# A change to a kernel

A Trainium2 kernel in raw Bass. Each change is traced through the code before it is run; then its result is given, and at the end why.

## The inputs

From the reference program:

~~~python
D_MODEL = 1024
BATCH = 1
SEQ = 4096
DEPTH = 1
DEC_BATCH = 8
DEC_SEQ = 8
PAST_LEN = 1024
PAGE_SIZE = 128
HEAD_DIM = 64
ROT_DIM = HEAD_DIM // 4
ROPE_THETA = 500000.0
EPS = 1e-6
A_HEADS = 6
A_KV_HEADS = 2
DILATED_PATTERNS = ((128, 1), (512, 4), (2048, 16))
WIN_MAX = max(w for w, _ in DILATED_PATTERNS)
B_HEADS = 6
B_KV_HEADS = 2
IDX_HEADS = 8
IDX_DIM = 64
TOPK_MAX = 256
Q_BLOCK = 128
C_HEADS = 4
MEM_LEN = 256
A_Q = A_HEADS * HEAD_DIM
A_KV = A_KV_HEADS * HEAD_DIM
B_Q = B_HEADS * HEAD_DIM
B_KV = B_KV_HEADS * HEAD_DIM
C_Q = C_HEADS * HEAD_DIM
MIX_WIDTH = A_Q + B_Q + C_Q
SPLIT_SIZES = (A_Q, A_KV, A_KV, A_Q, B_Q, B_KV, B_KV, IDX_HEADS * IDX_DIM, IDX_DIM, IDX_HEADS, B_Q, C_Q, C_Q)
SPLIT_POINTS = tuple(int(v) for v in np.cumsum(SPLIT_SIZES)[:-1])
IN_WIDTH = sum(SPLIT_SIZES)
kernel_name = 'hymba_dilated_dsa_memory_step'
_drawn_inputs = setup_inputs
def setup_inputs(seed: int = 0) -> dict:
    key = jax.random.key(seed)
    ks = jax.random.split(key, 20)
    f32 = jnp.float32
    n_pages = PAST_LEN // PAGE_SIZE
    n_phys = (DEC_BATCH * n_pages * 5) // 4
    lw = min(WIN_MAX, PAST_LEN)
    nrm = lambda k, shape, scale=1.0: jax.random.normal(k, shape, f32) * scale
    page_table = jax.random.permutation(ks[10], n_phys)[: DEC_BATCH * n_pages].reshape(DEC_BATCH, n_pages).astype(jnp.int32)
    return {
        'x_prompt': nrm(ks[0], (BATCH, SEQ, D_MODEL)),
        'x_sample': nrm(ks[1], (DEC_BATCH, DEC_SEQ, D_MODEL)),
        'mem_prompt': nrm(ks[2], (BATCH, MEM_LEN, D_MODEL)),
        'cache_win_k': nrm(ks[3], (DEPTH, DEC_BATCH, lw, A_KV_HEADS, HEAD_DIM)),
        'cache_win_v': nrm(ks[4], (DEPTH, DEC_BATCH, lw, A_KV_HEADS, HEAD_DIM)),
        'cache_dsa_k': nrm(ks[5], (DEPTH, n_phys, PAGE_SIZE, B_KV_HEADS, HEAD_DIM)),
        'cache_dsa_v': nrm(ks[6], (DEPTH, n_phys, PAGE_SIZE, B_KV_HEADS, HEAD_DIM)),
        'cache_idx_k': nrm(ks[7], (DEPTH, n_phys, PAGE_SIZE, IDX_DIM)),
        'cache_mem_k': nrm(ks[8], (DEPTH, DEC_BATCH, MEM_LEN, C_HEADS, HEAD_DIM)),
        'cache_mem_v': nrm(ks[9], (DEPTH, DEC_BATCH, MEM_LEN, C_HEADS, HEAD_DIM)),
        'page_table': page_table,
        'g_in': 1.0 + nrm(ks[11], (DEPTH, D_MODEL), 0.01),
        'w_in': nrm(ks[12], (DEPTH, D_MODEL, IN_WIDTH), D_MODEL ** -0.5),
        'w_out': nrm(ks[13], (DEPTH, MIX_WIDTH, D_MODEL), MIX_WIDTH ** -0.5),
        'g_mem': 1.0 + nrm(ks[14], (DEPTH, D_MODEL), 0.01),
        'w_mem_kv': nrm(ks[15], (DEPTH, D_MODEL, 2 * C_Q), D_MODEL ** -0.5),
        'g_final': 1.0 + nrm(ks[16], (D_MODEL,), 0.01),
    }
def setup_inputs(seed=0):
    import zlib
    import numpy as np
    out = dict(_drawn_inputs(seed))
    spreads = {}
    factors = {'g_in': 5.516, 'g_mem': 5.765, 'g_final': 5.715}
    for name, (base, spread) in spreads.items():
        noise = np.random.default_rng([zlib.crc32(name.encode()), seed]).standard_normal(out[name].shape)
        drawn = base * np.exp(spread * noise) if base else spread * noise
        out[name] = __import__('jax').numpy.asarray(drawn.astype(out[name].dtype))
    for name, factor in factors.items():
        out[name] = (out[name] * factor).astype(out[name].dtype)
    return out
~~~

## The kernel

This version passes the check below. Parts that the changes do not touch are left out, as marked.

~~~python
import math
from contextlib import ExitStack
import numpy as np
import concourse.bass as bass
from concourse import mybir
F32 = mybir.dt.float32
BF16 = mybir.dt.bfloat16
U16 = mybir.dt.uint16
I32 = mybir.dt.int32
ALU = mybir.AluOpType
ACT = mybir.ActivationFunctionType
AX = mybir.AxisListType
P = 128
D = 1024
SEQ = 4096
NT = SEQ // P
# ... lines 17 to 22 left out
HD = 64
MEM = 256
EPS = 1e-6
TOPK = 256
# ... lines 27 to 29 left out
NEG = -1.0e30
FAR = -3.0e38
# ... lines 32 to 40 left out
def project_tokens(nc, ins, outs, scr):
    NLAST = NT // 2
    with ExitStack() as ctx:
        def sb(name, shape, dt=F32):
            return ctx.enter_context(nc.sbuf_tensor("t_" + name, shape, dt))
        def sem(name):
            return ctx.enter_context(nc.semaphore("t_" + name))
# ... lines 48 to 63 left out
        xp = [ctx.enter_context(nc.psum_tensor(f"t_xp{i}", [P, 4, P], F32)) for i in range(2)]
        zp = [ctx.enter_context(nc.psum_tensor(f"t_zp{i}", [P, 512], F32)) for i in range(2)]
        tp = [ctx.enter_context(nc.psum_tensor(f"t_tp{i}", [P, 4, P], F32)) for i in range(2)]
        kp = [ctx.enter_context(nc.psum_tensor(f"t_kp{i}", [P, 2, P], F32)) for i in range(2)]
        const_in, rope_in = sem("const_in"), sem("rope_in")
# ... lines 69 to 361 left out
            def tile(u, p, prev, ahead):
                pe.wait_ge(xT_ready, 2 * (2 * u + p) + 2)
                for c in range(NZ):
                    if c == 2:
                        turn_z(*prev, 0, 2)
                    if c == 3:
                        turn_z(*prev, 2, 4)
                    if c == 5:
                        turn_x(*ahead)
                    chunk(u, p, c)
# ... lines 372 to 414 left out
DILATIONS = (1, 4, 16)
PW = 6 * HD + 12
# ... lines 417 to 422 left out
def attend_window(nc, ins, outs, scr):
# ... lines 424 to 434 left out
    RING = 6
    OUTS = 5
    def group_of(t):
        return max(g for g in range(GROUPS) if STARTS[g] <= t * P)
    with ExitStack() as ctx:
        def sb(name, shape, dt=F32):
            return ctx.enter_context(nc.sbuf_tensor("w_" + name, shape, dt))
        def sem(name):
            return ctx.enter_context(nc.semaphore("w_" + name))
# ... lines 444 to 449 left out
        S = sb("S", [P, RING, 2, 2 * P])
        PT = sb("PT", [P, RING, 4, P])
        o = sb("o", [P, OUTS, PW])
        linv = sb("linv", [P, 2, 4])
        SC = [[ctx.enter_context(nc.psum_tensor(f"w_SC{a}{s}", [P, 2, 2 * P], F32)) for s in range(2)]
              for a in range(2)]
        TP = [ctx.enter_context(nc.psum_tensor(f"w_TP{i}", [P, 4, P], F32)) for i in range(2)]
        OP = [ctx.enter_context(nc.psum_tensor(f"w_OP{i}", [P, 8, HD], F32)) for i in range(2)]
        const_in, c_in = sem("const_in"), sem("c_in")
        keys_in = [sem(f"keys_in{g}") for g in range(GROUPS)]
        v_in = [None, sem("v4_in"), sem("v16_in")]
        zeroed, gathered, s_ready, s_biased, exp_done, p_turned, pT_ready, pv_done, inverted, o_out = (
            sem(n) for n in ("zeroed", "gathered", "s_ready", "s_biased", "exp_done", "p_turned", "pT_ready", "pv_done",
                             "inverted", "o_out"))
# ... lines 464 to 502 left out
        def _(pool):
            def gather(which, piece):
# ... lines 505 to 509 left out
                if n <= m:
                    r, at = piece * n // m, piece * n % m
# ... lines 512 to 533 left out
        def _(pe):
# ... lines 535 to 562 left out
            def turn(u, i):
# ... lines 564 to 567 left out
                for b in units[u].blocks:
                    for s in range(2):
                        mm = pe.transpose(TP[k % 2][:, 2 * b + s, :], S[:, k % RING, s, b * P:(b + 1) * P], ident[:, :])
                mm.then_inc(p_turned, 1)
            def values(u, i):
# ... lines 573 to 576 left out
                for s in range(2):
                    for b in U.blocks:
# ... lines 579 to 585 left out
                        mm = pe.matmul(OP[u % 2][:, h, :], PT[:, k % RING, 2 * b + s, :], val,
# ... lines 587 to 612 left out
        def _(dve):
            def bias(u, i):
# ... lines 615 to 626 left out
            def pT_out(u, i):
# ... lines 628 to 632 left out
                dve.tensor_copy(PT[:, k % RING, b0:4, :], TP[k % 2][:, b0:4, :]).then_inc(pT_ready, 1)
            dve.wait_ge(const_in, 32)
# ... lines 635 to 637 left out
            for u, U in enumerate(units):
# ... lines 639 to 647 left out
                if U.kind == "C":
                    dve.wait_ge(exp_done, 2 * upto[u + 1])
                    if u >= NU - NT + 2:
                        dve.wait_ge(o_out, u - 1)
                    dve.reciprocal(linv[:, u % 2, :], o[:, u % OUTS, 390:394]).then_inc(inverted, 1)
        @block.scalar
        def _(act):
            def exps(u, i):
                U, k = units[u], upto[u] + i
                w0 = P * U.blocks[0]
                for s in range(2):
                    h = i + 3 * s if U.kind == "A" else 2 * i + s
                    act.wait_ge(s_biased, 2 * k + s + 1)
                    act.activation(S[:, k % RING, s, w0:2 * P], S[:, k % RING, s, w0:2 * P], ACT.Exp, scale=-1.0,
                                   bias=o[:, u % OUTS, 384 + h:385 + h], accum_out=o[:, u % OUTS, 390 + h:391 + h])\
                        .then_inc(exp_done, 1)
            def out(u):
                U = units[u]
                act.wait_ge(pv_done, upto[u + 1])
                if U.kind == "A":
                    act.activation(o[:, u % OUTS, 0:384], OP[u % 2][:, 0:6, :].rearrange("q h d -> q (h d)"), ACT.Copy)\
                        .then_inc(o_out, 1)
                else:
                    act.wait_ge(inverted, u - (NU - NT) + 1)
                    for h in range(4):
                        mm = act.activation(o[:, u % OUTS, h * HD:(h + 1) * HD], OP[u % 2][:, h, :], ACT.Copy,
                                            scale=linv[:, u % 2, h:h + 1])
                    mm.then_inc(o_out, 1)
            for i in range(3):
                exps(0, i)
            for u in range(NU):
                if u + 1 < NU:
                    for i in range(units[u + 1].pairs):
                        exps(u + 1, i)
# ... lines 682 to 692 stand in the diff
    return [(a, min(step, hi - a)) for a in range(lo, hi, step)]
def attend_sparse(nc, ins, outs, scr):
    HEADS = 6
    NH = NT * HEADS
    LOOK = 2
    def n_chunks(t):
        return t // 4 + 1
# ... lines 700 to 703 left out
    def tile_of(n):
        return n // HEADS
    def slots_of(n):
        qk = n_chunks(tile_of(n)) if n < NH else 0
        return max(qk, n_chunks(tile_of(n - LOOK)) if n >= LOOK else 0)
# ... lines 709 to 711 left out
    slots = {}
# ... lines 713 to 716 left out
    in_order = [at for t in sorted(slots) for at in slots[t]]
    turned = [(n - LOOK, g) if n >= LOOK and g < n_chunks(tile_of(n - LOOK)) else None for n, g in in_order]
    def turned_at(s):
        return turned[s] if 0 <= s < len(turned) else None
    def index_share(n, g):
        t = n // HEADS + 2
        if t >= NT:
            return []
        s, ns = place[n, g]
        items = index_items(t)
# ... lines 727 to 735 stand in the diff
        if not 2 <= t < NT:
            return []
        s, ns = place[n, g]
        parts = search_parts(t)
        last = len(parts) - 1
        return [part for i, part in enumerate(parts) if (i * (ns - 1) // len(parts) if i < last else ns - 1) == s]
# ... lines 742 to 744 left out
    def ends_here(n, g):
        s, ns = place[n, g]
        return 2 <= n // HEADS + 1 < NT and s == ns - 1
    first_chunk, first_exp, first_item, first_sum = [0], [0], [0], [0]
    for n in range(NH):
        first_chunk.append(first_chunk[-1] + n_chunks(tile_of(n)))
        first_exp.append(first_exp[-1] + (n_chunks(tile_of(n)) + 1) // 2)
    for t in range(NT):
        first_item.append(first_item[-1] + (8 * n_chunks(t) if t >= 2 else 0))
        first_sum.append(first_sum[-1] + (8 * ((n_chunks(t) + 1) // 2) if t >= 2 else 0))
# ... lines 755 to 761 stand in the diff
            if n < NH and g < n_chunks(tile_of(n)):
                ring["B", n, g] = len(ring_users)
                ring_users.append(("B", first_chunk[n] + g + 1))
            for t, k in index_share(n, g):
                ring["I", t, k] = len(ring_users)
                ring_users.append(("I", first_item[t] + k + 1))
            if asks_here(n, g):
                t = n // HEADS + 1
                ring["U", t] = len(ring_users)
                ring_users.append(("U", t - 1))
    with ExitStack() as ctx:
        def sb(name, shape, dt=F32):
# ... lines 774 to 780 stand in the diff
        S = sb("S", [P, 3, SEQ])
        X = sb("X", [P, 2, SEQ])
        Y = sb("Y", [P, SEQ])
        GE = Y[:, :].bitcast(BF16)[:, 0:SEQ]
        GT = Y[:, :].bitcast(BF16)[:, SEQ:2 * SEQ]
        G = GT
        bias = sb("bias", [P, SEQ], BF16)
        rank = bias[:, :].bitcast(U16)
        ties = sb("ties", [P, SEQ])
        relu = sb("relu", [P, 3, 1024])
# ... lines 791 to 800 stand in the diff
        pow2, wtab = sb("pow2", [P, SLOW_ROUNDS + 1]), sb("wtab", [P, SLOW_ROUNDS + 1])
        ranks, pick = sb("ranks", [P, 8]), sb("pick", [P, 8])
# ... lines 803 to 809 stand in the diff
        bq_in = [sem(f"bq_in{p}") for p in range(2)]
# ... lines 811 to 823 stand in the diff
            def index_queries(t):
                p = t % 2
                for a in range(2):
                    for s in range(2):
                        sp.dma_start(iq[a * HD:(a + 1) * HD, p, s:8:2, :],
# ... lines 829 to 835 left out
                                 qkT[t * P + s * HD:t * P + (s + 1) * HD, T_BQ * P:T_CQ * P]
                                 .rearrange("p (s c) -> p s c", c=P)).then_inc(bq_in[p], 16)
            def keys(g):
                rows = slice(1024 * g, 1024 * (g + 1))
                for dst, slot in ((ikT, T_IK), (bkT, T_BK)):
# ... lines 841 to 847 stand in the diff
                    page = sp.value_load(table[0:1, n * PAGES + b:n * PAGES + b + 1], min_val=0,
                                         max_val=ins["cache_idx_k"].shape[0] // PAGE - 1)
                    for name, to in (("cache_idx_k", "page_i"), ("cache_dsa_k", "page_k"), ("cache_dsa_v", "page_v")):
                        sp.dma_start(scr[to][n * PAST + b * PAGE:n * PAST + (b + 1) * PAGE, :],
                                     ins[name][bass.ds(page * PAGE, PAGE), :]).then_inc(const_in, 16)
            def store(t):
                sp.wait_ge(o_out, HEADS * (t + 1))
                sp.dma_start(scr["o"][t * P:(t + 1) * P, 384:768], o[:, t % 2, :]).then_inc(stored[t % 2], 16)
            for dst, src in ((ident, "ident"), (causal, "causal"), (signs, "signs"), (pow2, "pow2"), (ranks, "ranks")):
                sp.dma_start(dst[:, :], ins[src]).then_inc(const_in, 16)
            sp.dma_start(search[:, :, :], ins["search"]).then_inc(const_in, 16)
            sp.dma_start(ties[:, :], ins["ties"].to_broadcast([P, SEQ])).then_inc(const_in, 16)
            sp.dma_start(table[:, :], ins["page_table"]).then_inc(const_in, 16)
            keys(0)
            sp.wait_ge(cleared, 1)
# ... lines 863 to 868 left out
            for i, name in enumerate(("win_k", "win_v")):
                sp.dma_start(outs[name], scr["akv"][SEQ - 2048:SEQ, i * P:(i + 1) * P]).then_inc(keys_in[3], 16)
            for t in range(NT):
                if t + 4 < NT:
                    sp.wait_ge(s_ready, ring["I", t + 2, 8 * n_chunks(t + 2) - 1] + 1)
                    sp.wait_ge(idx_added, first_sum[t + 3])
                    index_queries(t + 4)
                if t + 2 < NT:
                    sp.wait_ge(s_ready, ring["B", HEADS * t + 5, n_chunks(t) - 1] + 1)
# ... lines 878 to 880 left out
                if 4 <= t < 4 + NSEQ:
                    sp.wait_ge(const_in, 128)
                    sort_pages(t - 4)
            store(NT - 1)
            sp.wait_ge(const_in, 128 + 16 * 3 * NSEQ * PAGES)
            sp.wait_ge(keys_in[3], KEYS_IN[3])
            for p in range(2):
                sp.wait_ge(stored[p], 16 * NT // 2)
        @block.tensor
        def _(pe):
            def bank(r):
                if r >= 4:
                    kind, count = ring_users[r - 4]
                    pe.wait_ge({"B": s_biased, "I": relu_done, "U": told}[kind], count)
# ... lines 895 to 903 left out
            def index(t, k):
                h, big, c = index_items(t)[k]
# ... lines 906 to 911 left out
            def count_undone(t):
                to = bank(ring["U", t])
                pe.wait_ge(asked, t - 1)
                pe.matmul(to[0:1, 0:1], col[:, BAD:BAD + 1], col[:, BAD:BAD + 1], start=True, stop=True)\
                    .then_inc(s_ready, 1)
            def turn(n, g):
                m = first_chunk[n] + g
                if g == 0:
                    pe.wait_ge(exp_done, first_exp[n + 1])
                if m >= 2:
                    pe.wait_ge(pT_ready, m - 1)
                for b in range(blocks(tile_of(n), g)):
                    c0 = 512 * g + b * P
                    mm = pe.transpose(TP[m % 2][:, b, :], S[:, n % 3, c0:c0 + P], ident[:, :])
                mm.then_inc(p_turned, 1)
            def values(n, g):
                t, s = tile_of(n), n % HEADS // 3
                m, last = first_chunk[n] + g, g == n_chunks(tile_of(n)) - 1
                if g == 0 and n >= 2:
# ... lines 931 to 940 stand in the diff
            for s, (n, g) in enumerate(in_order):
                if turned_at(s):
                    turn(*turned_at(s))
                if n < NH and g < n_chunks(tile_of(n)):
                    scores(n, g)
# ... lines 946 to 952 left out
        @block.scalar
        def _(act):
            STATISTIC_AT = [("centre",), ("begin",), ("count", 0, 0), ("count", 1, 0)]
            def exps(n, big):
                t, p = tile_of(n), n % 2
# ... lines 958 to 967 stand in the diff
                    act.wait_ge(pv_done, m - 1)
                act.wait_ge(p_turned, m + 1)
                act.activation(PT[:, m % 2, 0:nb, :], TP[m % 2][:, 0:nb, :], ACT.Copy).then_inc(pT_ready, 1)
            def relus(t, k):
                h, big, c = index_items(t)[k]
# ... lines 973 to 979 left out
            def statistic(t, i):
                L = P * (t + 1)
                if i == 0:
                    act.wait_ge(idx_added, first_sum[t + 1])
                    if t > 2:
                        act.wait_ge(picked, t - 2)
                    act.activation(G[:, 0:L], X[:, t % 2, 0:L], ACT.Copy, accum_out=col[:, SUM:SUM + 1])\
                        .then_inc(stats, 1)
                elif i == 1:
                    act.wait_ge(step, first_step[t] + 1)
                    act.activation(G[:, 0:L], X[:, t % 2, 0:L], ACT.Relu, bias=col[:, MU:MU + 1],
                                   accum_out=col[:, POS:POS + 1]).then_inc(stats, 1)
                else:
                    act.wait_ge(step, first_step[t] + 3)
# ... lines 994 to 1007 stand in the diff
                    out(at[0])
            for s, (n, g) in enumerate(in_order):
                if turned_at(s):
                    pT_out(*turned_at(s))
                out_if_last(turned_at(s - 2))
                if 1 <= n <= NH and g % 2 == 0 and g < n_chunks(tile_of(n - 1)):
                    exps(n - 1, g // 2)
                for t, k in index_share(n, g):
                    relus(t, k)
# ... lines 1017 to 1022 stand in the diff
        def _(dve):
            def c(i, n=1):
                return col[:, i:i + n]
            done = [0]
            def link(ins_):
                done[0] += 1
                ins_.then_inc(step, 1)
                dve.wait_ge(step, done[0])
            def biased(n, g):
                t, p = tile_of(n), n % 2
                w, r = width(t, g), ring["B", n, g]
                if g == 0 and n >= 3:
                    dve.wait_ge(p_turned, first_chunk[n - 2])
                dve.wait_ge(s_ready, r + 1)
                cols = slice(512 * g, 512 * g + w)
                dve.tensor_tensor_reduce(S[:, n % 3, cols], SC[r % 4][:, 0:w], bias[:, cols], -SCALE, -FAR,
                                         ALU.add, ALU.min, mc[:, p, g:g + 1]).then_inc(s_biased, 1)
                if g == n_chunks(t) - 1:
                    if n >= 2:
                        dve.wait_ge(exp_done, first_exp[n - 1])
                    dve.wait_ge(s_biased, first_chunk[n + 1])
# ... lines 1044 to 1057 stand in the diff
                    return
                a, b = 1024 * big, min(1024 * (big + 1), P * (t + 1))
                j = first_sum[t] + 8 * big + h
                x, r, w = X[:, t % 2, a:b], relu[:, j % 3, 0:b - a], iw[:, t % 2, h:h + 1]
                if k == 0:
                    dve.wait_ge(iq_in[t % 2], 80 * (t // 2))
                dve.wait_ge(relu_done, first_item[t] + k + 1)
                if h == 0:
                    dve.scalar_tensor_tensor(x, r, w, ties[:, a:b], ALU.mult, ALU.add).then_inc(idx_added, 1)
                else:
                    dve.wait_ge(idx_added, j)
                    dve.scalar_tensor_tensor(x, r, w, x, ALU.mult, ALU.add).then_inc(idx_added, 1)
            def centre(t):
                L = P * (t + 1)
                dve.wait_ge(stats, 4 * (t - 2) + 1)
                link(dve.tensor_scalar(c(MU, 2), signs[:, 0:2], c(SUM), 1.0 / L, ALU.mult, ALU.mult))
            def begin(t):
                L, x = P * (t + 1), X[:, t % 2, :]
                dve.wait_ge(stats, 4 * (t - 2) + 2)
# ... lines 1077 to 1081 left out
            def around_zero(t):
                def pairs(i):
                    return c(i, 4).rearrange("q (z s) -> q z s", z=2)
                dve.wait_ge(stats, 4 * (t - 2) + 4)
# ... lines 1086 to 1090 left out
                link(dve.tensor_tensor(c(ZC + 4, 4), c(ZS, 4), c(ZP, 4), ALU.add))
                tried = c(ZC, 8).rearrange("q (a z s) -> q z a s", a=2, z=2)
                for z in range(2):
                    v = c(V, 4).rearrange("q (a s) -> q a s", a=2)
                    link(dve.tensor_tensor(v, v, tried[:, z, :, :], ALU.min))
# ... lines 1096 to 1127 stand in the diff
                    link(dve.scalar_tensor_tensor(c(ST), c(V + 2), c(RS), c(DS), ALU.mult, ALU.mult))
                    link(dve.scalar_tensor_tensor(c(W, 2), c(ST).to_broadcast([P, 2]), c(V), signs[:, 0:2],
                                                  ALU.subtract, ALU.mult))
            def mask(t, i):
                a, w = pieces(t)[i]
                link(dve.scalar_tensor_tensor(Y[:, a:a + w], G[:, a:a + w], FAR, X[:, t % 2, a:a + w],
                                              ALU.mult, ALU.add))
            def next_eight(t, i):
# ... lines 1136 to 1155 stand in the diff
                dve.tensor_copy(bias[:, P:2 * P], causal[:, :]).then_inc(passed, 1)
                dve.wait_ge(passed, 2)
            def part(t, name, *at):
                {"centre": centre, "begin": begin, "count": count, "mask": mask, "eight": next_eight, "take": take,
                 "bias": make_bias}[name](t, *at)
            def search_all(t):
                L, x = P * (t + 1), X[:, t % 2, :]
# ... lines 1163 to 1170 left out
                for k in range(SLOW_ROUNDS):
                    link(dve.tensor_scalar(GE[:, 0:L], x[:, 0:L], c(MID), None, ALU.is_ge, ALU.add,
                                           accum_out=c(CNT)))
# ... lines 1174 to 1197 left out
            def finish(t):
                dve.wait_ge(s_ready, ring["U", t] + 1)
                dve.sem_inc(passed, 1)
                link(dve.tensor_copy(undone[:, :], SC[ring["U", t] % 4][0:1, 0:1]))
                dve.sem_inc(told, 1)
                left = dve.value_load(undone[0:1, 0:1], min_val=0, max_val=P)
                before = done[0]
                with dve.If(left > 0):
                    search_all(t)
                    dve.sem_inc(passed, 1)
                assert done[0] - before == SLOW_STEPS, done[0] - before
                with dve.Else():
                    dve.sem_inc(step, SLOW_STEPS)
                dve.wait_ge(step, done[0])
                dve.sem_inc(picked, 1)
                assert done[0] == first_step[t + 1], (done[0], t)
# ... lines 1214 to 1233 stand in the diff
    L = KEYS
    ROWS = {"A": 48, "B": 48, "C": 32}
    units = [(kind, n) for kind in "CAB" for n in range(NSEQ)]
    NU = len(units)
    def chunks(u):
# ... lines 1239 to 1241 left out
    first_chunk, first_turn = [0], [0]
# ... lines 1243 to 1271 left out
    with ExitStack() as ctx:
        def sb(name, shape, dt=F32):
            return ctx.enter_context(nc.sbuf_tensor("d_" + name, shape, dt))
        def sem(name):
            return ctx.enter_context(nc.semaphore("d_" + name))
# ... lines 1277 to 1282 left out
        S = sb("S", [48, 2, PAST + P])
        PT = sb("PT", [P, 2, 9 * 48])
# ... lines 1285 to 1290 left out
        X, Y, bias = sb("X", [R, L]), sb("Y", [R, L]), sb("bias", [R, L])
        GE = Y[:, :].bitcast(BF16)[:, 0:L]
        GT = Y[:, :].bitcast(BF16)[:, L:2 * L]
        rank = sb("rank", [R, L], U16)
        col, top8, pick, ranks = sb("col", [R, 24]), sb("top8", [R, 8]), sb("pick", [R, 8]), sb("ranks", [R, 8])
        wtab, pow2 = sb("wtab", [R, SLOW_ROUNDS + 1]), sb("pow2", [R, SLOW_ROUNDS + 1])
        mx, mjunk, negm = sb("mx", [48, 2, 4]), sb("mjunk", [48, 2, 4]), sb("negm", [48, 2])
        lparts, ljunk, lsum, linv = sb("lparts", [48, 2, 4]), sb("ljunk", [48, 2, 4]), sb("lsum", [48, 2]), sb("linv", [48, 2])
# ... lines 1299 to 1301 left out
        OP = [ctx.enter_context(nc.psum_tensor(f"d_OP{i}", [P, 512], F32)) for i in range(3)]
# ... lines 1303 to 1309 left out
        chunk_max, max_ready, exp_done, l_summed, inv_ready, v_done, o_out = (
            sem(n) for n in ("chunk_max", "max_ready", "exp_done", "l_summed", "inv_ready", "v_done", "o_out"))
        step, bias_ready, stored = (sem(n) for n in ("step", "bias_ready", "stored"))
# ... lines 1313 to 1322 left out
        def _(sp):
# ... lines 1324 to 1328 left out
            def store(kind, row, column, head):
                at = {"A": 0, "B": 384, "C": 768}[kind] + head * HD
# ... lines 1331 to 1369 left out
        def _(pe):
            def turn_bank(name):
                m = turn_at[name]
                if m >= 2:
                    who, count = turn_users[m - 2]
                    pe.wait_ge({"keys": keys_out, "probs": probs_out}[who], count)
                return TR[m % 2]
            def score_bank(name):
                m = score_at[name]
                if m >= 3:
                    who, count = score_users[m - 3]
                    pe.wait_ge({"relu": relu_done, "exp": exp_done}[who], count)
                return SC[m % 3]
            def turn_index(n):
                pe.wait_ge(i_in[n // 4], 16 * 4)
                for i in range(2):
                    to = turn_bank(("I", n, i))
                    for j in range(4):
                        mm = pe.transpose(to[0:HD, j * P:(j + 1) * P], ikn[:, n, 4 * i + j, :], ident[:, :])
# ... lines 1389 to 1402 left out
            def turn_keys(u):
# ... lines 1404 to 1408 left out
                for i in range(key_turns(u)):
                    to = turn_bank(("K", u, i))
                    for j in range(4):
                        src = ck[:, n, j % 2, j // 2 * P:(j // 2 + 1) * P] if kind == "C" else kn[:, n, 4 * i + j, :]
                        mm = pe.transpose(to[:, j * P:(j + 1) * P], src, ident[:, :])
                    mm.then_inc(turned, 1)
            def scores(u):
                kind, n = units[u]
                p, rows, now = u % 2, ROWS[kind], slice(n * TDEC, (n + 1) * TDEC)
                if kind == "C":
                    pe.wait_ge(keys_out, 2 * NSEQ + first_turn[u + 1])
                    to = score_bank((u, 0))
                    for s in range(2):
                        mm = pe.matmul(to[0:rows, 0:MEM], qc[:, s, n, :], kT[:, p, s * MEM:(s + 1) * MEM],
# ... lines 1423 to 1441 left out
            def turn_probs(u):
# ... lines 1443 to 1446 left out
                for b in range(2 if kind == "C" else 9):
                    mm = pe.transpose(to[:, b * rows:(b + 1) * rows], S[0:rows, u % 2, b * P:(b + 1) * P],
# ... lines 1449 to 1537 left out
            def c(i):
                return col[:, i:i + 1]
            def link(ins_):
                done[0] += 1
                ins_.then_inc(step, 1)
                dve.wait_ge(step, done[0])
# ... lines 1544 to 1579 left out
            def inverse(u):
                rows, p, k = ROWS[units[u][0]], u % 2, len(chunks(u))
                dve.wait_ge(exp_done, first_chunk[u + 1])
                dve.tensor_scalar(ljunk[0:rows, p, 0:k], lparts[0:rows, p, 0:k], 1.0, None, ALU.mult, ALU.add,
                                  accum_out=lsum[0:rows, p:p + 1]).then_inc(l_summed, 1)
                if u >= 2:
                    dve.wait_ge(o_out, u - 1)
                dve.wait_ge(l_summed, u + 1)
                dve.reciprocal(linv[0:rows, p:p + 1], lsum[0:rows, p:p + 1]).then_inc(inv_ready, 1)
# ... lines 1589 to 1635 left out
            def part(u):
                if u == 0:
                    bracket()
                elif u <= 12:
                    rounds(2 * u - 2, 2 * u)
                elif u < 16:
                    (mask_above, pick_value, make_bias)[u - 13]()
# ... lines 1643 to 1660 left out
def project_out(nc, ins, outs, scr):
    NLAST = NT // 2
    with ExitStack() as ctx:
        def sb(name, shape, dt=F32):
            return ctx.enter_context(nc.sbuf_tensor("f_" + name, shape, dt))
        def sem(name):
            return ctx.enter_context(nc.semaphore("f_" + name))
# ... lines 1668 to 1671 left out
        part = sb("part", [P, 2, len(DILATIONS), PW])
        share = sb("share", [P, 2, len(DILATIONS), 6])
        low, lsum = sb("low", [P, 2, 6]), sb("lsum", [P, 2, 6])
        junk = sb("junk", [P, D])
        ssq, ms, sd, rstd = (sb(n, [P, 2]) for n in ("ssq", "ms", "sd", "rstd"))
        tp = [ctx.enter_context(nc.psum_tensor(f"f_tp{i}", [P, 512], F32)) for i in range(2)]
        zp = [ctx.enter_context(nc.psum_tensor(f"f_zp{i}", [P, 512], F32)) for i in range(4)]
        const_in = sem("const_in")
# ... lines 1680 to 1738 left out
                def link(ins, i):
                    ins.then_inc(shared, 1)
                    dve.wait_ge(shared, n + i)
# ... lines 1742 to 1852 left out
        def _(pe):
            def turn(u, p, start):
                pe.wait_ge(mixed, 2 * u + p + 1)
                for k in range(KD):
                    if k % 4 == 0 and not start:
                        pe.wait_ge(mixT_ready, 4 * u + 2 * p - 1 + k // 4)
                    mm = pe.transpose(tp[k // 4][:, k % 4 * P:(k % 4 + 1) * P], o[:, p, k * P:(k + 1) * P],
# ... lines 1860 to 1862 left out
            def product(u, p, start):
                pe.wait_ge(mixT_ready, 4 * u + 2 * p + 2)
                for i in range(2):
                    if not start:
                        pe.wait_ge(h_ready, 4 * u + 2 * p - 3 + i)
                    for k in range(KD):
                        mm = pe.matmul(zp[2 * p + i][:, :], mixT[:, p, k * P:(k + 1) * P],
                                       w[:, k, i * 512:(i + 1) * 512], start=(k == 0), stop=(k == KD - 1))
                    mm.then_inc(z_ready, 1)
            pe.wait_ge(const_in, 16 * (KD + 2))
# ... lines 1873 to 1891 left out
def shape_tables():
# ... lines 1893 to 1914 left out
    grid = np.linspace(-4.0, 4.0, 8001)
    above = np.array([0.5 * math.erfc(v / math.sqrt(2.0)) for v in grid])
    z = np.interp(-np.minimum((TOPK - 4) / seen, 0.985), -above, grid)
    slope = math.sqrt(2.0 * math.pi) * np.exp(0.5 * z * z) / seen
    search = np.stack([-z, z, -slope, slope, seen - AIM, np.full(SEQ, AIM)], axis=1)
# ... lines 1920 to 1927 stand in the diff
    return {"ident": np.eye(P, dtype=f), "rope": rope, "window_s": window_s, "spread": spread, "sel": sel,
            "causal": causal, "causal_s": causal_s, "pow2": pow2, "ranks": ranks, "band": band,
            "search": search, "signs": signs, "ties": ties}
def build(nc, ins, outs, scr):
    project_tokens(nc, ins, outs, scr)
# ... lines 1933 to 1945 left out
def kernel(**inputs):
# ... lines 1947 to 1959 left out
    arrays, ins, outs, scr = {}, {}, {}, {}
    given = {name: _np.asarray(inputs[name]).reshape(shape) for name, shape in views.items()}
    given.update(shape_tables())
    for name, a in given.items():
        a = _np.ascontiguousarray(a)
        arrays[f"in_{name}"] = a
        ins[name] = nc.dram_tensor(f"in_{name}", a.shape, _mybir.dt.from_np(a.dtype), kind="ExternalInput").ap()
    for name, shape in _OUTS:
        outs[name] = nc.dram_tensor(f"out_{name}", shape, F32, kind="ExternalOutput").ap()
    for name, shape in SCRATCH.items():
        scr[name] = nc.dram_tensor(f"scr_{name}", shape, F32, kind="Internal").ap()
# ... lines 1971 to 1974 left out
~~~

## The check

Each version is built for the chip and then run in the instruction-level simulator with its race detector on. The run must end, and the outputs must be finite and agree with the reference within bounds. A version can fail by a data race, a semaphore race, a deadlock, NaN or inf, wrong values, a read of memory that it has not written, or a refusal by the build. The simulator fills memory that was never written with NaN and refuses most reads of bytes that still belong to an earlier tile.

## Change 1, to the kernel above

~~~diff
--- before.py
+++ after.py
@@ -682,11 +682,11 @@
                 if u:
                     out(u - 1)
             out(NU - 1)
-AIM, COUNTS, SLOW_ROUNDS = 251.5, 8, 24
+AIM, COUNTS, SLOW_ROUNDS = 252.5, 7, 24
 PIECE = 1024
 (SUM, POS, SD, MU, MU_, W, W_1, W_2, W_3, PEN, PEN_1, W2, W2_1, W2_2, W2_3, V, V_1, V_2, V_3, DEV, DS, DS_1, RS, ST, CNT,
  BAD, RMIN, RMAX, RANGE, MID, MARGIN, HI, LO, KTH, RK, FEW, MANY, T1, CUT, REST, FLOOR, Z, Z_1, ZF, ZF_1) = range(45)
-ZS, ZP, ZC, CN, CN_JUNK = 45, 49, 53, 61, 65
+ZS, ZP, ZC, CN, CN_JUNK, FIRST, DIFF, UNDER = 45, 49, 53, 61, 65, 69, 73, 77
 TIE = 2.0 ** -110
 SLOW_STEPS = 22 + 3 * SLOW_ROUNDS
 def spans(lo, hi, step):
@@ -727,9 +727,16 @@
         return [(t, k) for k in range(len(items) * s // ns, len(items) * (s + 1) // ns)]
     def pieces(t):
         return spans(0, P * (t + 1), PIECE)
+    def lent(t):
+        return len(pieces(t)) // 2
+    def count_steps(t, k):
+        return 4 + (len(pieces(t)) > 1) + {0: 2, 1: 12}.get(k, 4)
+    def counted_before(t, k):
+        return sum(lent(u) * (COUNTS - 1) for u in range(2, t)) + lent(t) * (k + 1)
     def search_parts(t):
         cut = range(len(pieces(t)))
-        return ([("centre",), ("begin",)] + [("count", k, i) for k in range(COUNTS) for i in cut]
+        return ([("centre",), ("begin",)]
+                + [("count", k, i) for k in range(COUNTS) for i in cut if k == COUNTS - 1 or i < len(cut) - lent(t)]
                 + [("mask", i) for i in cut] + [("eight", i) for i in cut] + [("take",), ("bias",)])
     def parts_here(n, g):
         t = n // HEADS + 1
@@ -755,7 +762,9 @@
     first_step = [0, 0, 0]
     for t in range(2, NT):
         n = len(pieces(t))
-        first_step.append(first_step[-1] + 79 + SLOW_STEPS + (COUNTS + n if n > 1 else 0))
+        whole = n > 1
+        first_step.append(first_step[-1] + 3 + sum(count_steps(t, k) for k in range(COUNTS - 1)) + 1 + whole
+                          + n + 1 + whole + 5 + SLOW_STEPS)
     ring, ring_users = {}, []
     for n in range(NH + LOOK):
         for g in range(slots_of(n)):
@@ -774,7 +783,7 @@
             return ctx.enter_context(nc.sbuf_tensor("p_" + name, shape, dt))
         def sem(name):
             return ctx.enter_context(nc.semaphore("p_" + name))
-        ikT, bkT, bv = sb("ikT", [P, SEQ]), sb("bkT", [P, SEQ]), sb("bv", [P, NT, P])
+        ikT, bkT, bv = sb("ikT", [P, SEQ]), sb("bkT", [P, SEQ]), sb("bv", [P, NT, P + 2])
         ident, causal = sb("ident", [P, P]), sb("causal", [P, P])
         iq, iw = sb("iq", [P, 2, 8, P]), sb("iw", [P, 2, 8])
         bq = sb("bq", [P, 2, HEADS, P])
@@ -791,10 +800,10 @@
         PT = sb("PT", [P, 2, 4, P])
         o = sb("o", [P, 2, HEADS * HD])
         mc, mjunk, negm = sb("mc", [P, 2, 8]), sb("mjunk", [P, 2, 8]), sb("negm", [P, 2])
-        lparts, ljunk, lsum, linv = sb("lparts", [P, 2, 4]), sb("ljunk", [P, 4]), sb("lsum", [P, 2]), sb("linv", [P, 2])
-        col = sb("col", [P, 72])
+        linv = sb("linv", [P, 2])
+        col = sb("col", [P, 80])
         search = sb("search", [P, NT, 6])
-        signs = sb("signs", [P, 20])
+        signs = sb("signs", [P, 24])
         top8, tops, vals = sb("top8", [P, 8]), sb("tops", [P, 32]), sb("vals", [P, 8])
         undone = sb("undone", [1, 1], I32)
         table = sb("table", [1, NSEQ * PAGES], I32)
@@ -803,7 +812,7 @@
         SC = [ctx.enter_context(nc.psum_tensor(f"p_SC{i}", [P, 512], F32)) for i in range(4)]
         TP = [ctx.enter_context(nc.psum_tensor(f"p_TP{i}", [P, 4, P], F32)) for i in range(2)]
         OP = [ctx.enter_context(nc.psum_tensor(f"p_OP{i}", [P, 512], F32)) for i in range(2)]
-        const_in, cleared, passed = sem("const_in"), sem("cleared"), sem("passed")
+        const_in, cleared, ones_set, passed = sem("const_in"), sem("cleared"), sem("ones_set"), sem("passed")
         keys_in = [sem(f"keys_in{g}") for g in range(4)]
         KEYS_IN = (48, 48, 48, 80)
         iq_in = [sem(f"iq_in{p}") for p in range(2)]
@@ -811,13 +820,16 @@
         stored = [sem(f"stored{p}") for p in range(2)]
         s_ready, relu_done, idx_added, s_biased, max_ready = (
             sem(n) for n in ("s_ready", "relu_done", "idx_added", "s_biased", "max_ready"))
-        exp_done, l_summed, inv_ready, p_turned, pT_ready, pv_done, o_out = (
-            sem(n) for n in ("exp_done", "l_summed", "inv_ready", "p_turned", "pT_ready", "pv_done", "o_out"))
-        step, stats, asked, told, picked = (sem(n) for n in ("step", "stats", "asked", "told", "picked"))
+        exp_done, inv_ready, p_turned, pT_ready, pv_done, o_out = (
+            sem(n) for n in ("exp_done", "inv_ready", "p_turned", "pT_ready", "pv_done", "o_out"))
+        step, stats, asked, told, picked, counted = (
+            sem(n) for n in ("step", "stats", "asked", "told", "picked", "counted"))
         block = ctx.enter_context(nc.Block())
         @block.gpsimd
         def _(pool):
             pool.memset(bq[:, :, :, :], 0.0).then_inc(cleared, 1)
+            for at in (0, P + 1):
+                pool.memset(bv[:, :, at:at + 1], 1.0).then_inc(ones_set, 1)
         @block.sync
         def _(sp):
             qkT = scr["qkT"]
@@ -841,7 +853,7 @@
                     sp.dma_start(dst[:, rows].rearrange("p (t c) -> p t c", c=P),
                                  qkT[rows, slot * P:(slot + 1) * P].rearrange("(t p) c -> p t c", p=P))\
                         .then_inc(keys_in[g], 16)
-                sp.dma_start(bv[:, 8 * g:8 * g + 8, :], outs["dsa_v"][rows, :].rearrange("(t p) c -> p t c", p=P))\
+                sp.dma_start(bv[:, 8 * g:8 * g + 8, 1:P + 1], outs["dsa_v"][rows, :].rearrange("(t p) c -> p t c", p=P))\
                     .then_inc(keys_in[g], 16)
             def sort_pages(n):
                 for b in range(PAGES):
@@ -931,10 +943,12 @@
                     pe.wait_ge(o_out, n - 1)
                 pe.wait_ge(pT_ready, m + 1)
                 for b in range(blocks(t, g)):
-                    mm = pe.matmul(OP[n % 2][:, 0:HD], PT[:, m % 2, b, :], bv[:, 4 * g + b, s * HD:(s + 1) * HD],
+                    mm = pe.matmul(OP[n % 2][:, 0:HD + 1], PT[:, m % 2, b, :],
+                                   bv[:, 4 * g + b, s * (HD + 1):(s + 1) * (HD + 1)],
                                    start=(g == 0 and b == 0), stop=(last and b == blocks(t, g) - 1))
                 mm.then_inc(pv_done, 1)
             pe.wait_ge(const_in, 128)
+            pe.wait_ge(ones_set, 2)
             pe.wait_ge(keys_in[0], KEYS_IN[0])
             for _ in range(12):
                 pe.matmul(OP[0][:, :], ikT[:, 0:P], ikT[:, 0:512], start=True, stop=True)
@@ -958,10 +972,8 @@
                 a, b = 1024 * big, min(1024 * (big + 1), P * (t + 1))
                 if big == 0:
                     act.wait_ge(max_ready, n + 1)
-                    if n >= 2:
-                        act.wait_ge(inv_ready, n - 1)
-                act.activation(S[:, n % 3, a:b], S[:, n % 3, a:b], ACT.Exp, scale=-1.0, bias=negm[:, p:p + 1],
-                               accum_out=lparts[:, p, big:big + 1]).then_inc(exp_done, 1)
+                act.activation(S[:, n % 3, a:b], S[:, n % 3, a:b], ACT.Exp, scale=-1.0, bias=negm[:, p:p + 1])\
+                    .then_inc(exp_done, 1)
             def pT_out(n, g):
                 m, nb = first_chunk[n] + g, blocks(tile_of(n), g)
                 if m >= 2:
@@ -994,14 +1006,20 @@
                     act.wait_ge(stats, 4 * (t - 2) + i)
                     act.activation(GE[:, 0:L], X[:, t % 2, 0:L], ACT.Sign, bias=signs[:, 12 + 2 * i:13 + 2 * i],
                                    accum_out=col[:, Z + i - 2:Z + i - 1]).then_inc(stats, 1)
+            def count(t, k, i):
+                a, w = pieces(t)[i]
+                act.wait_ge(step, first_step[t] + 3 + sum(count_steps(t, j) for j in range(k)))
+                act.activation(G[:, a:a + w], X[:, t % 2, a:a + w], ACT.Sign, bias=col[:, W:W + 1],
+                               accum_out=col[:, CN + i:CN + i + 1]).then_inc(counted, 1)
             def out(n):
                 t, p = tile_of(n), n % 2
                 if n % HEADS == 0 and t >= 2:
                     act.wait_ge(stored[t % 2], 16 * (t // 2))
-                act.wait_ge(pv_done, first_chunk[n + 1])
                 act.wait_ge(inv_ready, n + 1)
                 h = n % HEADS
-                act.activation(o[:, t % 2, h * HD:(h + 1) * HD], OP[p][:, 0:HD], ACT.Copy, scale=linv[:, p:p + 1])\
+                at = 0 if h // 3 else 1
+                act.activation(o[:, t % 2, h * HD:(h + 1) * HD], OP[p][:, at:at + HD], ACT.Copy,
+                               scale=linv[:, p:p + 1])\
                     .then_inc(o_out, 1)
             def out_if_last(at):
                 if at and at[1] == n_chunks(tile_of(at[0])) - 1:
@@ -1017,6 +1035,10 @@
                 for part in parts_here(n, g):
                     if part in STATISTIC_AT:
                         statistic(n // HEADS + 1, STATISTIC_AT.index(part))
+                for part in parts_here(n, g):
+                    if part[0] == "count" and part[1] < COUNTS - 1 and part[2] < lent(n // HEADS + 1):
+                        t = n // HEADS + 1
+                        count(t, part[1], len(pieces(t)) - lent(t) + part[2])
             for s in range(len(in_order) - 2, len(in_order)):
                 out_if_last(turned_at(s))
         @block.vector
@@ -1044,14 +1066,15 @@
                     dve.tensor_scalar(mjunk[:, p, 0:g + 1], mc[:, p, 0:g + 1], 1.0, None, ALU.mult, ALU.min,
                                       accum_out=negm[:, p:p + 1]).then_inc(max_ready, 1)
             def inverse(n):
-                p, pieces = n % 2, first_exp[n + 1] - first_exp[n]
-                dve.wait_ge(exp_done, first_exp[n + 1])
-                dve.tensor_scalar(ljunk[:, 0:pieces], lparts[:, p, 0:pieces], 1.0, None, ALU.mult, ALU.add,
-                                  accum_out=lsum[:, p:p + 1]).then_inc(l_summed, 1)
+                p = n % 2
+                at = HD if n % HEADS // 3 else 0
+                dve.wait_ge(pv_done, first_chunk[n + 1])
                 if n >= 2:
                     dve.wait_ge(o_out, n - 1)
-                dve.wait_ge(l_summed, n + 1)
-                dve.reciprocal(linv[:, p:p + 1], lsum[:, p:p + 1]).then_inc(inv_ready, 1)
+                dve.reciprocal(linv[:, p:p + 1], OP[p][:, at:at + 1]).then_inc(inv_ready, 1)
+            def inverse_if_last(at):
+                if at and at[1] == n_chunks(tile_of(at[0])) - 1:
+                    inverse(at[0])
             def add_index(t, k):
                 h, big, cc = index_items(t)[k]
                 if cc != min(2 * big + 1, n_chunks(t) - 1):
@@ -1096,32 +1119,41 @@
             def count(t, k, i):
                 a, w = pieces(t)[i]
                 n = len(pieces(t))
+                own = n if k == COUNTS - 1 else n - lent(t)
                 passed_ = dve.tensor_scalar(G[:, a:a + w], X[:, t % 2, a:a + w], c(W + 1), None, ALU.is_gt, ALU.add,
                                             accum_out=c(CN + i) if n > 1 else c(CNT))
-                if i < n - 1:
+                if i < own - 1:
                     return
                 link(passed_)
-                if n > 1:
+                if own < n:
+                    dve.wait_ge(counted, counted_before(t, k))
+                    signed = sum(w for a, w in pieces(t)[own:])
+                    link(dve.tensor_tensor_reduce(c(CN_JUNK, n), c(CN, n), signs[:, 22 - own:22 - own + n], 1.0,
+                                                  signed / 2, ALU.mult, ALU.add, c(CNT)))
+                elif n > 1:
                     link(dve.tensor_scalar(c(CN_JUNK, n), c(CN, n), 1.0, None, ALU.mult, ALU.add, accum_out=c(CNT)))
                 if k == COUNTS - 1:
-                    link(dve.tensor_scalar(c(DEV), c(CNT), -AIM, None, ALU.add))
-                    link(dve.tensor_tensor(c(DEV), c(DEV), c(DEV), ALU.mult))
-                    link(dve.tensor_scalar(c(BAD), c(DEV), 16.0, None, ALU.is_gt))
-                    dve.sem_inc(asked, 1)
                     return
                 link(dve.scalar_tensor_tensor(c(W + 2, 2), c(CNT).to_broadcast([P, 2]), AIM, signs[:, 2:4],
                                               ALU.subtract, ALU.mult))
                 if k == 0:
                     dve.tensor_tensor(c(DEV), c(W + 2), c(SD), ALU.mult)
-                link(dve.tensor_scalar(c(PEN, 2), c(W + 2, 2), 0.0, 1.0e30, ALU.is_lt, ALU.mult))
-                link(dve.tensor_tensor(c(W2, 4).rearrange("q (a b) -> q a b", a=2),
-                                       c(W, 4).rearrange("q (a b) -> q a b", a=2),
-                                       c(PEN, 2).unsqueeze(1).to_broadcast([P, 2, 2]), ALU.add))
+                link(dve.scalar_tensor_tensor(c(W2, 4).rearrange("q (a b) -> q a b", a=2),
+                                              c(W + 2, 2).unsqueeze(1).to_broadcast([P, 2, 2]), -1.0e30,
+                                              c(W, 4).rearrange("q (a b) -> q a b", a=2), ALU.mult, ALU.max))
                 link(dve.tensor_tensor(c(V, 4), c(V, 4), c(W2, 4), ALU.min))
                 if k == 1:
                     around_zero(t)
                 if k == 0:
+                    link(dve.tensor_copy(c(FIRST, 4), c(W, 4)))
                     link(dve.scalar_tensor_tensor(c(W, 2), search[:, t, 2:4], c(DEV), c(W, 2), ALU.mult, ALU.add))
+                elif k == 1:
+                    link(dve.tensor_tensor(c(DIFF, 4), c(FIRST, 4), c(W, 4), ALU.subtract))
+                    link(dve.reciprocal(c(RS), c(DIFF + 2)))
+                    link(dve.scalar_tensor_tensor(c(ST), c(DIFF), c(RS), c(W + 2), ALU.mult, ALU.mult))
+                    link(dve.scalar_tensor_tensor(c(UNDER), c(ST), c(W + 1), c(V + 1), ALU.add, ALU.min))
+                    link(dve.scalar_tensor_tensor(c(ST), c(V), -1.0, c(UNDER), ALU.mult, ALU.max))
+                    link(dve.tensor_tensor(c(W, 2), c(ST).to_broadcast([P, 2]), signs[:, 0:2], ALU.mult))
                 else:
                     link(dve.tensor_tensor(c(DS, 2), col[:, V:V + 4:2], col[:, V + 1:V + 4:2], ALU.add))
                     link(dve.reciprocal(c(RS), c(DS + 1)))
@@ -1136,20 +1168,21 @@
                 a, w = pieces(t)[i]
                 n = len(pieces(t))
                 if i == 0:
-                    dve.tensor_scalar(vals[:, :], signs[:, 8:16], c(CNT), -FAR, ALU.is_lt, ALU.mult)
+                    dve.tensor_scalar(vals[:, :], signs[:, 8:16], c(CNT), None, ALU.is_equal)
                 best = dve.max(tops[:, 8 * i:8 * i + 8] if n > 1 else top8[:, :], Y[:, a:a + w])
                 if i == n - 1:
                     link(best)
                     if n > 1:
                         link(dve.max(top8[:, :], tops[:, 0:8 * n]))
             def take(t):
-                L = P * (t + 1)
-                link(dve.tensor_tensor(vals[:, :], vals[:, :], top8[:, :], ALU.add))
-                link(dve.match_replace(Y[:, 0:L], vals[:, :], Y[:, 0:L], FAR))
+                link(dve.tensor_tensor_reduce(pick[:, :], vals[:, :], top8[:, :], 1.0, 0.0, ALU.mult, ALU.add, c(KTH)))
+                link(dve.tensor_scalar(pick[:, 0:7], top8[:, 0:7], c(KTH), None, ALU.is_gt, ALU.add, accum_out=c(RK)))
+                link(dve.tensor_scalar(c(BAD), c(RK), c(CNT), float(TOPK), ALU.add, ALU.not_equal))
+                dve.sem_inc(asked, 1)
             def make_bias(t):
                 L = P * (t + 1)
                 dve.wait_ge(s_biased, first_chunk[HEADS * t])
-                link(dve.tensor_scalar(bias[:, 0:L], Y[:, 0:L], -2.9e38, NEG, ALU.is_gt, ALU.mult))
+                link(dve.tensor_scalar(bias[:, 0:L], X[:, t % 2, 0:L], c(KTH), NEG, ALU.is_le, ALU.mult))
             def all_seen():
                 dve.wait_ge(s_biased, first_chunk[HEADS])
                 dve.memset(bias[:, 0:P], 0.0)
@@ -1214,20 +1247,20 @@
             dve.wait_ge(const_in, 128)
             dve.tensor_copy(bias[:, 0:P], causal[:, :]).then_inc(passed, 1)
             dve.wait_ge(passed, 1)
-            for n in range(NH + LOOK):
-                for g in range(slots_of(n)):
-                    if n < NH and g < n_chunks(tile_of(n)):
-                        biased(n, g)
-                    if g == 0 and n >= LOOK:
-                        inverse(n - LOOK)
-                    for t, k in index_share(n, g):
-                        add_index(t, k)
-                    for i in parts_here(n, g):
-                        part(n // HEADS + 1, *i)
-                    if ends_here(n, g):
-                        finish(n // HEADS + 1)
-                    if (n, g) == slots[0][-1]:
-                        all_seen()
+            for s, (n, g) in enumerate(in_order):
+                inverse_if_last(turned_at(s - 2))
+                if n < NH and g < n_chunks(tile_of(n)):
+                    biased(n, g)
+                for t, k in index_share(n, g):
+                    add_index(t, k)
+                for i in parts_here(n, g):
+                    part(n // HEADS + 1, *i)
+                if ends_here(n, g):
+                    finish(n // HEADS + 1)
+                if (n, g) == slots[0][-1]:
+                    all_seen()
+            for s in range(len(in_order) - 2, len(in_order)):
+                inverse_if_last(turned_at(s))
 def attend_sampled(nc, ins, outs, scr):
     R, NEW = NDEC, PAST
     KEYS = PAST + TDEC
@@ -1920,8 +1953,8 @@
     search = search.reshape(NT, P, 6).transpose(1, 0, 2).astype(f)
     ties = (-TIE * np.arange(1, SEQ + 1)).astype(f)[None]
     edge = -TIE * (SEQ + 1)
-    signs = np.tile(np.concatenate([[-1, 1, 1, -1, 3, 5, 0, 0], TOPK - np.arange(1, 9),
-                                    [0, 0, -edge, edge]]), (P, 1)).astype(f)
+    signs = np.tile(np.concatenate([[-1, 1, 1, -1, 3, 5, 0, 0], TOPK - np.arange(8),
+                                    [0, 0, -edge, edge], [1, 1, 0.5, 0.5]]), (P, 1)).astype(f)
     causal_s = np.where(np.arange(TDEC)[None, :] <= t, 0.0, NEG).astype(f)
     pow2 = np.tile(2.0 ** -np.arange(SLOW_ROUNDS + 1), (P, 1)).astype(f)
     ranks = np.tile(np.arange(1, 9), (P, 1)).astype(f)
~~~

### Trace

1. Hunks in order.
 - Constants: AIM 252.5, COUNTS 7, and new `col` columns FIRST 69, DIFF 73, UNDER 77.
 - `lent`, `count_steps`, `counted_before`; `search_parts` drops lent pieces; `first_step` has a new formula.
 - `bv` becomes [P,NT,130]; `col` 80; `signs` 24; `lparts`, `ljunk`, `lsum` go.
 - Semaphores `ones_set` and `counted` appear; `l_summed` goes. Pool sets ones in `bv` columns 0 and 129; the DMA targets 1:129.
 - `values` writes 65 columns of OP. `exps` loses `accum_out` and the `inv_ready` wait.
 - ScalarE gains `count`; `out` loses its `pv_done` wait and reads at an offset.
 - VectorE: `inverse` reads OP; `count`, eight, `take` and `make_bias` are rewritten; `asked` moves to `take`; the main loop is re-ordered; the `signs` table changes.

2. Space, in bytes per partition. S 49152, X 32768, Y 16384, bias 8192, ties 16384, relu 12288, ikT and bkT 32768, bv 16640, ident and causal 1024, iq and iw 8256, bq 6144, PT 4096, o 3072, and about 2044 of small tiles: 209212. The Trainium skill's SBUF page gives about 208 KiB usable. It fits, with about 3,600 to spare before any padding of small tiles.

3. Do the step counts match? For k=0 the links are passed, (sum if whole), W+2, W2, V, FIRST, W: 6+whole, equal to 4+whole+2. For k=1: 4+whole, then `around_zero`, then DIFF, RS, ST, UNDER, ST, W, which is 6. `around_zero` must supply 6. The old constant 79 minus the other 71 printed links leaves 8 for `begin` plus `around_zero`. `begin` takes 2, because ScalarE waits for `first_step[t] + 3` after it, so 6 remain. For k=2..5: 4+whole+4. Last count 1+whole, masks n, eight 1+whole, take 3, bias 1, finish copy 1. This agrees with the formula.

4. Piece split. n=1: lent 0. n=2: own 1, lent 1. n=3: own 2, lent 1, so ScalarE part 0 takes piece 2. n=4: own 2, and parts 0 and 1 take pieces 2 and 3. `signs[22-own:22-own+n]` with `[1,1,0.5,0.5]` at 20..23 gives 1 for own and 0.5 for lent. The start value `signed / 2` turns a sign sum into a count above the threshold.

5. Could ScalarE's `count` race? It writes lent columns of G and `CN+i`, and reads W. It waits for `step` at the end of count k-1, after VectorE has read CN and written W. VectorE waits `counted` at lent*(k+1) plus earlier tiles' lent*6 before combining or changing W. `statistic` 2 and 3 write GE, the other half of Y. At k=6 VectorE counts every piece itself, after all lent work has been waited for. X of the searched tile has the other parity from the tile being indexed. Ordered.

6. Could the count pair deadlock? In one slot ScalarE issues statistics before counts; each statistic waits only for `centre` or `begin` steps or for earlier statistics. ScalarE's count (k,i) stands in the slot of VectorE's count (k,i), and needs only the steps of k-1. VectorE's last own piece is never in an earlier slot. No cycle there.

7. The ones column. s=0 reads bv 0:65 = [1, v0..v63]; s=1 reads 65:130 = [v64..v127, 1]. `inverse` takes column 0 or 64 and `out` starts at 1 or 0: matched. PE waits `ones_set` 2; the DMA and memset bytes are disjoint. 65 fp32 columns stay in one bank.

8. OP bank. VectorE reads OP[p] after `pv_done` reaches `first_chunk[n + 1]`; ScalarE reads it after `inv_ready` n+1; PE rewrites it for n+2 after `o_out` n+1. The PSUM page calls two engines in one bank and quadrant a collision; these waits separate all three. `linv[p]` is rewritten only after `o_out` n-1. The removed `lparts` wait has no buffer left to guard.

9. VectorE now waits for turned slot s-2 at the start of slot s. PE's remaining loop lines are left out; ScalarE already required the same `pv_done` in that slot before its relus. Nothing printed gives PE a need for VectorE's slot s first.

10. `asked` moves from the last count to `take`. The body of `asks_here` is left out, so which slot makes PE wait is not visible. `take` lies in slot (len-2)*(ns-1)//len, for tile 2 slot 11*5//13 = 4 of 0..5. No finding can rest on this.

11. Selection. The test 256-j == CNT picks top8[j], the 257th largest, and `is_le KTH` masks it and everything below, leaving 256. RK=j verifies it. With CNT=248, all of `vals` is 0 and RK is at most 7: the sum 255 is marked BAD. CNT above 256 is also BAD. Row 256 sees 257 keys, enough.

12. Bracket. W+2 is CNT-252.5, at least 0.5 in size for integral CNT. max(W, -1e30*(W+2)) gives W, or a large positive value, as the old penalty did. A tie in Sign could yield a half count, which is rare.

13. The new k=1 arm: `DIFF = FIRST - W`, then `dve.reciprocal(c(RS), c(DIFF + 2))`. DIFF+2 is (CNT0-252.5)-(CNT1-252.5). What keeps it from zero? The old divisor DS+1 is the sum of two bracket sides, kept nonnegative by the penalty. This one is a difference of two counts. If CNT0 = 252, d0 = -0.5, and the threshold moves by roughly half an element's spacing; often no value lies in between, so CNT1 = 252 and DIFF+2 = 0. Low rows of tile 2 invite it as well: with 258 seen, both trials may lie below every seen key, so both counts are 258. There are 30 searched tiles of 128 rows, 3840 rows, so some row meeting this is almost certain. RS becomes 1/0 = inf, and ST = DIFF*inf*d1 is infinite.

14. Does it spread? `UNDER = min(ST + W1, V1)` and then max with -V bring it back to finite when DIFF is nonzero. With V finite, W is finite and later rounds recover, so outputs would probably be right. The clamp comes after RS and ST have been written as inf; no printed line guards the divisor. The check counts an inf on the way as a failure; whether an intermediate inf is flagged is not shown in the code.

15. Weighing. Races, layout, counts and space close with the lines above. The zero divisor at k=1 follows from the data for tile 2 onward, and nothing printed prevents it. The hidden slot of `asks_here` is a lesser risk. The forecast is an infinity in RS and ST during the search of an early tile, with a real chance that the clamp makes it harmless and the version passes.

Verdict before the run: it produces NaN or inf (chance of passing: 43 in 100).

### Result

The version produced NaN or inf.

~~~text
NonfiniteError: p_col has 7 nonfinite elements, 5.46875%
~~~

## Trying a fix

Step 13 found it. The 7 nonfinite elements of `p_col`, 5.46875% of 128, fit one column, `RS`, in seven rows whose counts agreed, so `DIFF + 2` was 0. The divisor must be nonzero before the reciprocal; the clamp on `UNDER` comes too late.

~~~diff
--- before.py
+++ after.py
@@ -731,5 +731,5 @@
         return len(pieces(t)) // 2
     def count_steps(t, k):
-        return 4 + (len(pieces(t)) > 1) + {0: 2, 1: 12}.get(k, 4)
+        return 4 + (len(pieces(t)) > 1) + {0: 2, 1: 14}.get(k, 4)
     def counted_before(t, k):
         return sum(lent(u) * (COUNTS - 1) for u in range(2, t)) + lent(t) * (k + 1)
@@ -1150,5 +1150,7 @@
                 elif k == 1:
                     link(dve.tensor_tensor(c(DIFF, 4), c(FIRST, 4), c(W, 4), ALU.subtract))
-                    link(dve.reciprocal(c(RS), c(DIFF + 2)))
+                    link(dve.scalar_tensor_tensor(c(RS), c(DIFF + 2), 0.0, c(FIRST + 2), ALU.is_equal, ALU.mult))
+                    link(dve.tensor_tensor(c(RS), c(RS), c(DIFF + 2), ALU.add))
+                    link(dve.reciprocal(c(RS), c(RS)))
                     link(dve.scalar_tensor_tensor(c(ST), c(DIFF), c(RS), c(W + 2), ALU.mult, ALU.mult))
                     link(dve.scalar_tensor_tensor(c(UNDER), c(ST), c(W + 1), c(V + 1), ALU.add, ALU.min))
~~~

Where the counts agree, the divisor becomes the first deviation, at least 0.5 for an integral count, so the same step is repeated and clamped. Other rows keep their divisor. Two more links need 14 in `count_steps`, which also feeds `first_step` and the waits of ScalarE. A half count of exactly 252.5 in both rounds could still give zero, but is rare. The left-out body of `asks_here` remains the main risk. Chance of passing: 82 in 100.

The patched version passed the check.

The run confirms the guarded divisor, the count of 14 and the unchanged order of `asked`, in the simulator only, not on a chip. The patch cures the fault for whole counts. If a Sign tie makes the first count exactly 252.5, `DEV` is 0, the threshold stays, both terms of `RS` are 0 and the infinity returns. It gives up two more links in each searched tile.

## Why change 1 failed

The rule that decides the case comes from the message and the check: an inf on the way can fail the run, even if it is clamped later. Before the change the printed threshold steps divided by `DS + 1`, the sum of the two bracket sides, one kept from trials above `AIM` and one from trials below it, so for whole counts the sides do not cancel. The new divisor at k = 1 is the difference of two trials that may both lie on the same side of `AIM`, and equal counts make it 0. On a chip the printed max with -V and min with V+1 would likely bring the threshold back, and BAD sends a missed row to the slow search. Not run; the start values of V are left out.

The trace in hindsight. The forecast was right, and step 13 decided it. Step 14 rightly saw that the clamp comes after the inf is written, and the result settles its doubt: the intermediate value is flagged. Step 6 is wrong on one point: statistic 0 waits for neither a `centre` nor a `begin` step nor an earlier statistic, but for `idx_added` at `first_sum[t + 1]` and, for t > 2, for `picked` at t - 2. The change leaves both waits as they were, and the patched version keeps them, so the conclusion of step 6 stands. Step 3 inferred the 6 links of `around_zero` from the old constant, and the passing run agrees with it. Step 10 rested on the left-out body of `asks_here`; the patched version keeps that order, so its doubt closes for the simulator.

To carry over. When a bracket width is replaced by a difference of two measured counts as a divisor, ask whether the two counts can be equal in any row; a clamp after the reciprocal does not stop a check that flags the inf.
